# Gating and issue point of the four GpSimd-queue loads that bring in the last three x tiles

A Trainium2 kernel in Tile, reviewed for correctness before it was run.

## The reference

~~~python
import numpy as np
def setup_inputs():
    batch, m, k, n = 16, 512, 1024, 768
    return {
        "x": np.random.randn(batch, m, k).astype(np.float32),
        "weight": np.random.randn(k, n).astype(np.float32),
        "sub_value": np.random.randn(batch, m, n).astype(np.float32),
    }
def reference(x: np.ndarray, weight: np.ndarray, sub_value: np.ndarray) -> np.ndarray:
    return (np.matmul(x, weight) - sub_value).astype(np.float32)
import numpy as _np_drawn
_drawn = setup_inputs
def setup_inputs():
    _np_drawn.random.seed(147538502)
    return _drawn()
~~~

## The kernel before

This version failed with a semaphore race:

~~~text
SemaphoreRace: Pool (I-106) waits for semaphore $113 lane4 >= 49, which can be met part-way through SP (I-89) (incremented it to 48), SP (I-93) (incremented it to 64): on hardware the wait may pass before all of it has landed.
~~~

~~~python
from contextlib import ExitStack
import concourse.bass as bass
import concourse.tile as tile
from concourse import bass_utils, mybir
from concourse._compat import with_exitstack
from concourse.ordered_engine_set import OrderedEngineSet
P = 128
Q = 32
F32 = mybir.dt.float32
F16 = mybir.dt.float16
SEGMENTS = [(at, 8) for at in range(0, 64, 8)]
NX, NSO = 16, 32
N16, NXT, NPT, NPO = 4, 4, 2, 3
N16P, NXTP = 2, 1
TA = 2
CA = 2
LEAD_DVE = 7
LEAD_TURN = 5
EARLY = 4
PER = 6
HEAD = 3
ON_DVE = frozenset(range(10, 60, 6))
HEAD_SLOT = None
LOOP = (4, 6, 10)
TRANSFERS = [
    ('x', 0, 1), ('w', 0, 1), ('x', 1, 1), ('w', 1, 1), ('x', 2, 1), ('w', 2, 1),
    ('x', 3, 2), ('w', 3, 1), ('s', 0, 1), ('x', 5, 3), ('s', 1, 3), ('x', 8, 4),
    ('s', 4, 4), ('x', 12, 4), ('s', 8, 8), ('x', 16, 2), ('x', 18, 6), ('s', 16, 8),
    ('x', 24, 8), ('o', 0, 8), ('s', 24, 8), ('x', 32, 8), ('s', 32, 8), ('x', 40, 8),
    ('o', 8, 8), ('o', 16, 8), ('s', 40, 8), ('x', 48, 8), ('s', 48, 8), ('x', 56, 5), ('p', 61, 3),
    ('o', 24, 8), ('o', 32, 8), ('s', 56, 8), ('o', 40, 8), ('o', 48, 8), ('o', 56, 5),
    ('o', 61, 2), ('o', 63, 1),
]
PARTS = (116, 121), (0, 56), (121, 128), (56, 116)
class Queue:
    def __init__(self, nc, engine):
        self.nc, self.engine, self.ops, self.seen = nc, engine, [], {}
    def add(self, make, waits=(), then=None, always=False):
        need = []
        for sem, value in waits:
            if value > 0 and (always or self.seen.get(sem.name, 0) < value):
                self.seen[sem.name] = value
                need.append((sem, value))
        self.ops.append((make, need, then))
    def emit(self, ops, value=lambda sem, v: v, after=lambda sem: None):
        for make, need, then in ops:
            for sem, v in need[:-1]:
                self.engine.wait_ge(sem, value(sem, v))
                after(sem)
            ins = make()
            if need:
                sem, v = need[-1]
                ins.wait_op(sem, value(sem, v), "sem-ge")
                after(sem)
            if then:
                ins.then_inc(*then)
    def emit_loop(self, bodies):
        first, second = bodies[0], bodies[1]
        sems, firsts, steps = {}, {}, {}
        for one in bodies:
            assert [[s.name for s, _ in n] for _, n, _ in one] == [[s.name for s, _ in n] for _, n, _ in first]
        for make, need, then in first:
            for sem, v in need:
                sems[sem.name] = sem
                firsts.setdefault(sem.name, []).append(v)
        later = {}
        for make, need, then in second:
            for sem, v in need:
                later.setdefault(sem.name, []).append(v)
        grow = {s: later[s][0] - firsts[s][0] for s in firsts}
        for n, one in enumerate(bodies):
            at = {s: iter(v) for s, v in firsts.items()}
            for _, need, _ in one:
                for sem, v in need:
                    assert v == next(at[sem.name]) + n * grow[sem.name]
        for s, v in firsts.items():
            steps[s] = [b - a for a, b in zip(v, v[1:] + [v[0] + grow[s]])]
        regs = {s: self.engine.alloc_register(f"at_{s}") for s in sems}
        for s, r in regs.items():
            self.engine.reg_mov(r, firsts[s][0])
        left = {s: iter(v) for s, v in steps.items()}
        def after(sem):
            step = next(left[sem.name])
            if step:
                self.engine.reg_add(regs[sem.name], regs[sem.name], step)
        with self.nc.Fori(0, len(bodies), engines=OrderedEngineSet([self.engine.engine]), head_slot=HEAD_SLOT):
            self.emit(first, value=lambda sem, v: regs[sem.name], after=after)
@with_exitstack
def kernel_body(
    ctx: ExitStack,
    tc: tile.TileContext,
    x: bass.AP,
    weight: bass.AP,
    sub_value: bass.AP,
    out: bass.AP,
):
    nc = tc.nc
    x_flat = x.flatten_outer_dims()
    sub_flat = sub_value.flatten_outer_dims()
    out_flat = out.flatten_outer_dims()
    M_TOT, K = x_flat.shape
    _, N = weight.shape
    n_mt = M_TOT // P
    NS = N // 2
    KW = K // 2
    n_c = KW // P
    def view(flat, at, n):
        first, size = next(one for one in SEGMENTS if one[0] <= at < sum(one))
        assert at + n <= first + size
        rows = flat[first * P : (first + size) * P].rearrange("(p j) c -> p j c", p=P, j=size)
        return rows[:, at - first : at - first + n]
    w_c = weight.rearrange("(c p r) n -> c p r n", p=P, r=2)
    section = ctx.enter_context(ExitStack())
    section.enter_context(tc.tile_critical(no_gpsimd_drain=True))
    def sbuf(name, shape, dtype):
        return ctx.enter_context(nc.sbuf_tensor(name, shape, dtype)).ap()
    def psum(name, shape, dtype):
        return ctx.enter_context(nc.psum_tensor(name, shape, dtype)).ap()
    ident = sbuf("ident", [P, P], F32)
    ones = sbuf("ones", [P, Q], F32)
    along = sbuf("along", [P, Q], F32)
    across = sbuf("across", [P, Q], F32)
    w_sb = sbuf("w_sb", [P, n_c, 2, N], F16)
    x_ring = sbuf("x_ring", [P, NX, K], F32)
    so_ring = sbuf("so_ring", [P, NSO, N], F32)
    x16_b = sbuf("x16_b", [P, N16, K], F16)
    xt_b = sbuf("xt_b", [P, NXT, K], F16)
    x16p_b = sbuf("x16p_b", [P, N16P, 2, K], F16)
    xtp_b = sbuf("xtp_b", [P, NXTP, 2, K], F16)
    idle_w = sbuf("idle_w", [P, P], F16)
    stub = sbuf("stub", [P, 2], F16)
    mark = sbuf("mark", [P, 1], F32)
    idle_x = sbuf("idle_x", [P, 512], F16)
    pt_b = psum("pt_b", [P, NPT, K], F16)
    po_b = psum("po_b", [P, NPO, 2, 512], F32)
    counter = {}
    for name in ("ident", "idle", "w", "cast", "evac", "pair", "turn", "mul", "finish"):
        counter[name] = tc.alloc_semaphore(name)
    so_far = dict.fromkeys(counter, 0)
    def count(name):
        so_far[name] += 1
        return (counter[name], 1)
    sp, pe = Queue(nc, nc.sync), Queue(nc, nc.tensor)
    act, dve, pool = Queue(nc, nc.scalar), Queue(nc, nc.vector), Queue(nc, nc.gpsimd)
    pool.add(lambda: nc.gpsimd.memset(idle_w, 0.0), then=count("idle"))
    pool.add(lambda: nc.gpsimd.memset(idle_x, 0.0), then=count("idle"))
    dve.add(lambda: nc.vector.memset(ones, 1.0), then=count("ident"))
    dve.add(lambda: nc.vector.memset(ident, 0.0), then=count("ident"))
    dve.add(lambda: nc.vector.tensor_tensor_scan(
        out=along, data0=ones, data1=ones, initial=0.0, op0=mybir.AluOpType.mult, op1=mybir.AluOpType.add,
    ), waits=[(counter["ident"], 1)], then=count("ident"))
    dve.add(lambda: nc.vector.transpose(across, along), waits=[(counter["ident"], 3)], then=count("ident"))
    for a in range(P // Q):
        here = slice(a * Q, (a + 1) * Q)
        dve.add(lambda here=here: nc.vector.tensor_tensor(
            out=ident[here, here], in0=along[here], in1=across[here], op=mybir.AluOpType.is_equal,
        ), waits=[(counter["ident"], 4)], then=count("ident"))
    made = so_far["ident"]
    ready = (counter["pair"], counter["evac"])
    def loaded_matmul(out, weights, moving, start, stop):
        with nc.discard():
            full = nc.tensor.matmul(out, weights, moving, start=start, stop=stop).ins
        return nc.tensor.add_instruction(mybir.InstMatmult(
            name=nc.get_next_instruction_name(), engine=full.engine, ins=list(full.ins), outs=list(full.outs),
            start_tensor_calc=full.start_tensor_calc, stop_tensor_calc=full.stop_tensor_calc,
            tile_size=full.tile_size, tile_position=full.tile_position, ldweights=False,
        ))
    landed = {}
    cast_at, evac_at, pair_at, turn_at, mul_at, finish_at, w_at = {}, {}, {}, {}, {}, {}, {}
    slot = {}
    used = dict.fromkeys(("x16", "xt", "x16p", "xtp", "pt", "po"), 0)
    holder = {}
    def take(pool_name, n, mi):
        b = used[pool_name] % n
        used[pool_name] += 1
        slot[pool_name, mi] = b
        before = holder.get((pool_name, b))
        holder[pool_name, b] = mi
        return b, before
    todo = list(TRANSFERS)
    done = {"w": set(), "x": set(), "s": set(), "o": set(), "cast": set(), "finish": set()}
    staged = {}
    lanes = []
    of_x, of_s, of_o = {}, {}, {}
    known = set()
    def lane(tag):
        for one in lanes:
            if one["tags"] <= known:
                break
        else:
            one = {"sem": tc.alloc_semaphore(f"lane{len(lanes)}"), "value": 0, "tags": set()}
            lanes.append(one)
        one["value"] += 16
        one["tags"].add(tag)
        return one["sem"], one["value"]
    def issue():
        nonlocal known
        while todo:
            kind, at, n = todo[0]
            span = set(range(at, at + n))
            old = {t - NX if kind in "xp" else t - NSO for t in span}
            need, by = {
                "w": (set(), "o"),
                "x": ({t for t in old if t >= 0}, "cast"),
                "p": (old, "cast"),
                "s": ({t for t in old if t >= 0}, "o"),
                "o": (span, "finish"),
            }[kind]
            if not need <= done[by]:
                return
            todo.pop(0)
            done["x" if kind == "p" else kind] |= span
            if kind == "p":
                here, there = x_ring[:, at % NX : at % NX + n], view(x_flat, at, n)
                sem, value = landed["x", at - 1][0]
                waits, parts = [(counter["cast"], max(cast_at[t] for t in need)), (sem, value - 15)], []
                for low, high in PARTS:
                    sem = tc.alloc_semaphore(f"part{low}")
                    pool.add(lambda low=low, high=high, here=here, there=there: nc.gpsimd.dma_start(
                        out=here[low:high], in_=there[low:high], max_dma_last_dim=2 * n * K,
                    ), waits, (sem, 16))
                    parts.append((sem, 16))
                for t in span:
                    landed["x", t] = parts
                continue
            if kind == "w":
                first = NSO - 2 * (n_c - at)
                st = so_ring[:, first : first + 2]
                sem, value = lane((kind, at))
                sp.add(lambda st=st, at=at: nc.sync.dma_start(out=st, in_=w_c[at]), then=(sem, 16))
                for r in range(2):
                    dve.add(
                        lambda at=at, r=r, st=st: nc.vector.tensor_copy(out=w_sb[:, at, r], in_=st[:, r]),
                        waits=[(sem, value)], then=count("w"),
                    )
                    staged[first + r] = so_far["w"]
                w_at[at] = so_far["w"]
                continue
            ring, size, flat = {
                "x": (x_ring, NX, x_flat), "s": (so_ring, NSO, sub_flat), "o": (so_ring, NSO, out_flat)
            }[kind]
            here = ring[:, at % size : at % size + n]
            there = view(flat, at, n)
            waits = []
            if kind == "x" and need:
                waits.append((counter["cast"], max(cast_at[t] for t in need)))
                last = max(need, key=lambda t: cast_at[t])
                known |= {tag for t, tag in of_x.items() if t in cast_at and cast_at[t] <= cast_at[last]}
            if kind == "s":
                for t in need:
                    waits += landed["o", t]
                    known.add(of_o[t])
                for t in span:
                    if t % NSO in staged:
                        waits.append((counter["w"], staged.pop(t % NSO)))
                        known |= {("w", c) for c in w_at if w_at[c] <= waits[-1][1]}
            if kind == "o":
                waits.append((counter["finish"], max(finish_at[t] for t in need)))
                known |= {of_s[t] for t in finish_at if finish_at[t] <= max(finish_at[u] for u in need)}
            sem, value = lane((kind, at))
            for t in span:
                landed[kind, t] = [(sem, value)]
                {"x": of_x, "s": of_s, "o": of_o}[kind][t] = (kind, at)
            if kind == "o":
                here, there = there, here
            sp.add(lambda here=here, there=there: nc.sync.dma_start(out=here, in_=there), waits, (sem, 16))
    def cast(mi):
        assert mi in done["x"]
        done["cast"].add(mi)
        x_in = x_ring[:, mi % NX]
        first = mi - mi % 2
        waits = list(landed["x", mi])
        if first in ON_DVE:
            if mi == first:
                b, before = take("x16p", N16P, mi)
                if before is not None:
                    waits.append((counter["pair"], pair_at[before]))
            to = x16p_b[:, slot["x16p", first], mi - first]
        else:
            b, before = take("x16", N16, mi)
            if before is not None:
                waits.append((counter["turn"], turn_at[before]))
            to = x16_b[:, b]
        act.add(lambda: nc.scalar.copy(out=to, in_=x_in), waits, count("cast"))
        cast_at[mi] = so_far["cast"]
        issue()
    def transposes(mi):
        def one(c):
            def f():
                waits = []
                if c == 0:
                    b, before = take("pt", NPT, mi)
                    waits.append((counter["cast"], cast_at[mi]))
                    if before is not None:
                        waits.append((counter["evac"], evac_at[before]))
                b = slot["pt", mi]
                words = pt_b[:, b].bitcast(F32)[:, c * P : (c + 1) * P]
                from_ = x16_b[:, slot["x16", mi]].bitcast(F32)[:, c * P : (c + 1) * P]
                last = c == n_c - 1
                pe.add(lambda: nc.tensor.transpose(words, from_, ident), waits, count("turn") if last else None)
                if last:
                    turn_at[mi] = so_far["turn"]
                    waits = [(counter["turn"], turn_at[mi])]
                    if mi - mi % 2 == EARLY:
                        if mi == EARLY:
                            take("xtp", NXTP, mi)
                        to = xtp_b[:, slot["xtp", EARLY], mi - EARLY]
                    else:
                        d, before = take("xt", NXT, mi)
                        if before is not None:
                            waits.append((counter["mul"], mul_at[before]))
                        to = xt_b[:, d]
                    act.add(lambda: nc.scalar.copy(out=to, in_=pt_b[:, b]), waits, count("evac"))
                    evac_at[mi] = so_far["evac"]
            return f
        return [one(c) for c in range(n_c)]
    def transposes_dve(mi):
        x16 = x16p_b[:, slot["x16p", mi]].bitcast(F32).rearrange("p j (c q) -> p (j c) q", c=n_c)
        blocks = [(a, b) for a in range(P // Q) for b in range(P // Q)]
        def one(n, a, b):
            def f():
                waits = []
                if n == 0:
                    d, before = take("xtp", NXTP, mi)
                    waits.append((counter["cast"], cast_at[mi + 1]))
                    if before is not None:
                        waits.append((counter["mul"], mul_at[before + 1]))
                xt = xtp_b[:, slot["xtp", mi]].bitcast(F32).rearrange("p j (c m) -> p (j c) m", c=n_c)
                last = n == len(blocks) - 1
                dve.add(lambda: nc.vector.transpose(
                    xt[b * Q : (b + 1) * Q, :, a * Q : (a + 1) * Q],
                    x16[a * Q : (a + 1) * Q, :, b * Q : (b + 1) * Q],
                ), waits, count("pair") if last else None)
                if last:
                    pair_at[mi] = so_far["pair"]
            return f
        return [one(n, a, b) for n, (a, b) in enumerate(blocks)]
    def matmuls(mi, c):
        first = mi - mi % 2
        on_dve = first in ON_DVE or first == EARLY
        waits = []
        if c == 0:
            b, before = take("po", NPO, mi)
            if on_dve:
                waits.append((counter["pair"], pair_at[first]))
            if not on_dve:
                waits.append((counter["evac"], evac_at[mi]))
            elif mi == first:
                waits.append((counter["evac"], evac_at[mi + 1 if mi == EARLY else mi - 1]))
            if before is not None:
                waits.append((counter["finish"], finish_at[before]))
        if mi < HEAD:
            waits.append((counter["w"], w_at[c]))
        xt = xtp_b[:, slot["xtp", first], mi - first] if on_dve else xt_b[:, slot["xt", mi]]
        po = po_b[:, slot["po", mi]]
        for r in range(2):
            weights = xt[:, 2 * P * c + r : 2 * P * (c + 1) : 2]
            pe.add(lambda weights=weights: nc.tensor.ldweights(weights, tile_position=(0, 0)), [w for w in waits if w[0] in ready])
            waits = [w for w in waits if w[0] not in ready]
            for h in range(2):
                last = c == n_c - 1 and r == 1 and h == 1
                pe.add(lambda r=r, h=h, weights=weights: loaded_matmul(
                    po[:, h, :NS],
                    weights,
                    w_sb[:, c, r, h * NS : (h + 1) * NS],
                    start=(c == 0 and r == 0),
                    stop=(c == n_c - 1 and r == 1),
                ), waits, count("mul") if last else None)
                waits = []
        if c == n_c - 1:
            mul_at[mi] = so_far["mul"]
    def finish(mi):
        assert mi in done["s"]
        done["finish"].add(mi)
        o = so_ring[:, mi % NSO].rearrange("p (h n) -> p h n", h=2)
        po = po_b[:, slot["po", mi]]
        dve.add(lambda: nc.vector.tensor_tensor(
            out=o, in0=po[:, :, :NS], in1=o, op=mybir.AluOpType.subtract
        ), [*landed["s", mi], (counter["mul"], mul_at[mi])], count("finish"))
        finish_at[mi] = so_far["finish"]
        issue()
    issue()
    def idle(n):
        pe.add(lambda: nc.tensor.ldweights(idle_w, tile_position=(0, 0)), [(counter["idle"], 2)])
        for _ in range(n):
            pe.add(lambda: loaded_matmul(po_b[:, NPO - 1, 0], idle_w, idle_x, start=True, stop=True))
    def lead(mi):
        return LEAD_DVE if mi - mi % 2 in ON_DVE else TA + CA
    def transpose_tile(mi):
        for f in transposes(mi):
            f()
    idle(13)
    cast(0)
    pe.add(lambda: loaded_matmul(po_b[:, NPO - 1, 0], idle_w, idle_x, start=True, stop=True), [(counter["ident"], made)])
    transpose_tile(0)
    idle(5)
    matmuls(0, 0)
    cast(1)
    transpose_tile(1)
    idle(4)
    matmuls(0, 1)
    matmuls(1, 0)
    matmuls(1, 1)
    cast(2)
    transpose_tile(2)
    idle(3)
    matmuls(0, 2)
    matmuls(1, 2)
    for c in range(3):
        matmuls(2, c)
    cast(3)
    transpose_tile(3)
    for mi in range(HEAD):
        matmuls(mi, 3)
        finish(mi)
    cast(HEAD + 1)
    transpose_tile(HEAD + 1)
    ahead = HEAD + TA
    if EARLY is not None:
        cast(HEAD + 2)
        tr = transposes(HEAD + 2)
        for c in range(n_c):
            matmuls(HEAD, c)
            for f in tr[2 * c : 2 * c + 2] if c < 2 else []:
                f()
        finish(HEAD)
        ahead += 1
    if EARLY is not None:
        pool.add(lambda: nc.gpsimd.memset(mark, 0.0), [(counter["evac"], evac_at[EARLY + 1])], count("pair"))
        pair_at[EARLY] = so_far["pair"]
    for mi in range(ahead, n_mt):
        if mi - lead(mi) <= HEAD:
            cast(mi)
    waiting = []
    marks = {}
    for mi in range(HEAD + (EARLY is not None), n_mt):
        marks[mi] = len(pe.ops)
        if LOOP and mi >= LOOP[0] and (mi - LOOP[0]) % LOOP[1] == 0 and mi <= LOOP[0] + LOOP[1] * LOOP[2]:
            pe.seen.clear()
        t = mi + TA
        tr = transposes(t) if ahead <= t < n_mt and t - t % 2 not in ON_DVE else []
        for c in range(n_c):
            matmuls(mi, c)
            if tr:
                tr[c]()
        for t in range(max(mi, ahead), n_mt + 2 * (EARLY is not None)):
            if t - (lead(t) if t < n_mt else LEAD_DVE) == mi:
                cast(t) if t < n_mt else act.add(
                    lambda t=t: nc.scalar.copy(out=stub[:, t - n_mt : t - n_mt + 1], in_=ident[:, :1]), [(counter["ident"], made)], count("cast")
                )
        finish(mi)
        if mi + LEAD_TURN in ON_DVE:
            waiting += transposes_dve(mi + LEAD_TURN)
        for f in waiting[:PER]:
            f()
        del waiting[:PER]
    assert not todo
    marks[n_mt] = len(pe.ops)
    for q in (sp, pool, act, dve):
        q.emit(q.ops)
    first, size, times = LOOP
    pe.emit(pe.ops[: marks[first]])
    ends = [marks[first + size * n] for n in range(times + 1)]
    pe.emit_loop([pe.ops[a:b] for a, b in zip(ends, ends[1:])])
    pe.emit(pe.ops[ends[-1] :])
    left = [one for one in lanes if not one["tags"] <= known]
    last = next(one for one in left if of_o[n_mt - 1] in one["tags"])
    for one in left:
        if one is not last:
            nc.sync.wait_ge(one["sem"], one["value"])
    section.close()
    with tc.tile_critical(sync_engine=mybir.EngineType.SP, no_gpsimd_drain=True):
        nc.sync.wait_ge(last["sem"], last["value"])
_INS = ['x', 'weight', 'sub_value']
_OUTS = [((16, 512, 768), 'float32')]
def kernel(**inputs):
    import numpy as _np
    import concourse.bacc as _bacc
    import concourse.tile as _tile
    from concourse import mybir as _mybir
    from concourse.bass_utils import run_bass_kernel_spmd as _run
    nc = _bacc.Bacc("TRN2", target_bir_lowering=False, num_devices=1)
    arrays, args = {}, []
    for name in _INS:
        a = _np.ascontiguousarray(inputs[name])
        if a.dtype.kind in "iu":
            a = a.astype(_np.int64)
        arrays[f"in_{name}_dram"] = a
        args.append(nc.dram_tensor(f"in_{name}_dram", a.shape, _mybir.dt.from_np(a.dtype), kind="ExternalInput").ap())
    for i, (shape, dtype) in enumerate(_OUTS):
        dt = _mybir.dt.from_np(_np.dtype(dtype))
        args.append(nc.dram_tensor(f"out_{i}_dram", shape, dt, kind="ExternalOutput").ap())
    with _tile.TileContext(nc) as tc:
        kernel_body(tc, *args)
    r = _run(nc, [arrays], core_ids=[0])
    got = tuple(r.results[0][f"out_{i}_dram"] for i in range(len(_OUTS)))
    return got[0]
~~~

## The change

The last three x tiles (61 to 63) are loaded by four partition-sliced DMAs on the GpSimd queue, each with its own semaphore. The earlier version timed them by a part-way wait on a sync-queue lane semaphore, which the checker rejected. This version times them by the ScalarE cast counter instead: the loads are queued when tile 53 is cast and wait for that cast. That also covers the release of ring slots 13 to 15 by the casts of tiles 45 to 47.

~~~diff
--- before.py
+++ after.py
@@ -30,8 +30,9 @@
     ('o', 8, 8), ('o', 16, 8), ('s', 40, 8), ('x', 48, 8), ('s', 48, 8), ('x', 56, 5), ('p', 61, 3),
     ('o', 24, 8), ('o', 32, 8), ('s', 56, 8), ('o', 40, 8), ('o', 48, 8), ('o', 56, 5),
     ('o', 61, 2), ('o', 63, 1),
 ]
+PARTS_AFTER = 53
 PARTS = (116, 121), (0, 56), (121, 128), (56, 116)
 class Queue:
     def __init__(self, nc, engine):
         self.nc, self.engine, self.ops, self.seen = nc, engine, [], {}
@@ -182,8 +183,9 @@
     staged = {}
     lanes = []
     of_x, of_s, of_o = {}, {}, {}
     known = set()
+    later = {}
     def lane(tag):
         for one in lanes:
             if one["tags"] <= known:
                 break
@@ -211,18 +213,17 @@
             todo.pop(0)
             done["x" if kind == "p" else kind] |= span
             if kind == "p":
                 here, there = x_ring[:, at % NX : at % NX + n], view(x_flat, at, n)
-                sem, value = landed["x", at - 1][0]
-                waits, parts = [(counter["cast"], max(cast_at[t] for t in need)), (sem, value - 15)], []
-                for low, high in PARTS:
-                    sem = tc.alloc_semaphore(f"part{low}")
-                    pool.add(lambda low=low, high=high, here=here, there=there: nc.gpsimd.dma_start(
-                        out=here[low:high], in_=there[low:high], max_dma_last_dim=2 * n * K,
-                    ), waits, (sem, 16))
-                    parts.append((sem, 16))
+                parts = [(tc.alloc_semaphore(f"part{low}"), 16) for low, _ in PARTS]
                 for t in span:
                     landed["x", t] = parts
+                def own():
+                    for (low, high), part in zip(PARTS, parts):
+                        pool.add(lambda low=low, high=high: nc.gpsimd.dma_start(
+                            out=here[low:high], in_=there[low:high], max_dma_last_dim=2 * n * K,
+                        ), [(counter["cast"], cast_at[PARTS_AFTER])], part)
+                later[PARTS_AFTER] = own
                 continue
             if kind == "w":
                 first = NSO - 2 * (n_c - at)
                 st = so_ring[:, first : first + 2]
@@ -282,8 +283,9 @@
                 waits.append((counter["turn"], turn_at[before]))
             to = x16_b[:, b]
         act.add(lambda: nc.scalar.copy(out=to, in_=x_in), waits, count("cast"))
         cast_at[mi] = so_far["cast"]
+        later.pop(mi, lambda: None)()
         issue()
     def transposes(mi):
         def one(c):
             def f():
~~~

## The check

The check is the build for the chip, then a run in the instruction-level simulator with its race detector on. The run must end, and the outputs must be finite and agree with the reference within bounds. The ways it can end:

A. it passes
B. a data race: two accesses to the same memory (SBUF, PSUM or DRAM) that nothing orders, a PSUM bank conflict among them
C. a semaphore race: a wait that different increments can meet, or an increment or clear that is not ordered with a wait and can change what the wait sees
D. deadlock or hang: instructions wait on each other for ever, whether the build finds the cycle, the simulator stops, or the run times out
E. NaN or inf turns up in an output or on the way
F. wrong values: finite, but they differ from the reference by more than the check allows
G. a read of memory that was never written or still holds another tile's data, or an access out of bounds
H. the build refuses the kernel: no space, an operand or instruction that the hardware rules do not allow, or a check of the builder such as low-precision accumulation
I. the chip stops the program with an error

## The review, before the run

**Old fault.** The wait `(sem, value - 15)` on a lane is gone. The new wait is `(counter["cast"], cast_at[PARTS_AFTER])`. Only ScalarE increments `cast`, by one and in order, so no partial DMA count can meet it. The Trainium skill's DMA page says only a full count of 16 means the data has landed. The part semaphores are waited on at 16, one DMA each.

**Issue point and count.** Tile 52 is in `ON_DVE`, so `lead(53)` is 7 and `cast(53)` is traced at mi=46. By then tiles 0 to 50, 52 and 53 are cast, so `cast_at[53]` is 53. Tile 45 is cast at mi=41, 46 at 39 and 47 at 40. The wait therefore covers the release of x_ring slots 13 to 15. Tile 61 is cast at mi=57, after `own()` has run. The Pool queue holds only three memsets before these DMAs, so no cycle appears.

**Least trusted: what `own()` captures.** The old lambda froze its operands with `here=here, there=there`. The new one is `lambda low=low, high=high: nc.gpsimd.dma_start(out=here[low:high], in_=there[low:high], ...)`. `here`, `there` and `n` are now free variables of the `issue()` frame and are read when the Pool queue is emitted. What matters is whether that same `issue()` call rebinds them after the `continue`.

- `('p', 61, 3)` needs casts 45, 46 and 47. The last of these is `cast(45)` at mi=41, so the `issue()` inside that call pops it.
- The loop then sees `('o', 24, 8)`. Finishes 0 to 40 are done, so it is popped and rebinds `here` and `there`.
- `('o', 32, 8)` needs finishes 32 to 39, which are done, so it is popped.
- `('s', 56, 8)` needs `o` 24 to 31, which was just marked done, so it is popped.
- `('o', 40, 8)` needs finishes up to 47, so the call returns.

The frame is left with `here = so_ring[:, 24:32]`, `there = view(sub_flat, 56, 8)` and `n = 8`. Both sides have shape [128, 8, 768], so the build accepts the four DMAs. `parts` is not rebound, so the semaphores still look right.

**Effect on so_ring slots 24 to 31.** The four Pool DMAs now write sub_value tiles 56 to 63 there, ordered only after cast 53. Three other parties use those bytes:
- SP's `('o', 24, 8)` store reads them. SP's own s56 load waits for `landed["o", t]`, but Pool does not. Cast 53 depends on x48 and earlier DVE pair work, neither of which implies that store is complete.
- SP's `('s', 56, 8)` load writes the same bytes, with no semaphore between it and Pool. The DMA page says nothing orders DMAs from different queues except completion semaphores.
- DVE `finish(56)` and the finishes after it read and rewrite these slots in place. They wait for `landed["s", mi]`, the SP lane, and `mul`. Only `cast(61)` and later casts wait for the part semaphores.

These are unordered write/read and write/write pairs on SBUF, which the race detector should report.

**Effect on x_ring.** Slots 13 to 15 are never reloaded. `cast(61)` to `cast(63)` would read tiles 45 to 47, so output tiles 61 to 63 would be finite and wrong. The run reaches the race first.

**Checked and found safe.**
- `PARTS` covers partitions 0 to 127 exactly once.
- `later` in `emit_loop` is a separate local name.
- `Queue.add` drops the repeated cast wait on Pool's second to fourth DMA, which is sound within one queue.
- `max_dma_last_dim = 16384` exceeds the 6144-element row.
- `pair` is incremented by Pool once. DVE's first `pair` increment follows `finish(5)` and hence the matmuls that waited for Pool's.
- The PE loop, PSUM slots and numerics are untouched.

Chances: A 3%, B 84%, C 4%, D 1%, E 1%, F 5%, G 1%, H 1%, I 0%.

Forecast: B.

## The result

The version failed with a data race.

~~~text
RaceCondition: Single-core race (core 0)
WRITE(so_ring) without proper synchronization with prior op READ(so_ring) that updates lane1 to 48, but this WRITE only waited on lane1 >= 32. Both are SDMA packets (numbered per (queue, engine) ring, over the whole run, in the order their producers registered them): prior is packets on HWDGE queue of SP (qSPDynamicHW) engines 0,1,2,3,4,5,6,7,8,9,10,11,12,13,14,15 (#30 on engine 0); current is packets on SWDGE queue 0 (qPoolDynamic) engines 0,1,2,3,4 (#0 on engine 0): different DMA queues, and nothing but a waited semaphore orders packets across queues. Remedy: wait the earlier DMA's semaphore [cut]
Prior Instruction I-94 :  SP DMACopy wait:S[finish]>=32 out=[dt.float32@out_0_dram_set+2359296:[[6144, 128], [1, 6144]]] in=[dt.float32@so_ring_set+18432:[[24576, 128], [1, 6144]]] queue=qSPDynamicHW mode=Copy oob_is_err=True cce_op=AluOpType.bypass single_packet=False ant_dge_precooked=True  update:S[lane1]+=16
Current Instruction I-105 :  PL DMACopy wait:S[cast]>=53 out=[dt.float32@so_ring_set+2869248:[[24576, 5], [3072, 2], [1, 3072]]] in=[dt.float32@in_sub_value_dram_set+6217728:[[6144, 5], [3072, 2], [1, 3072]]] queue=qPoolDynamic mode=Copy oob_is_err=True cce_op=AluOpType.bypass single_packet=False ant_dge_precooked=False  update:S[part116]+=16
~~~

## The repair

A later version passed the same check. Against the failing version:

~~~diff
--- before.py
+++ after.py
@@ -217,7 +217,7 @@
                 parts = [(tc.alloc_semaphore(f"part{low}"), 16) for low, _ in PARTS]
                 for t in span:
                     landed["x", t] = parts
-                def own():
+                def own(here=here, there=there, n=n, parts=parts):
                     for (low, high), part in zip(PARTS, parts):
                         pool.add(lambda low=low, high=high: nc.gpsimd.dma_start(
                             out=here[low:high], in_=there[low:high], max_dma_last_dim=2 * n * K,
~~~

## Why

The fault is late binding in `own()`. The version before froze two operands in each lambda with `here=here, there=there`. The new lambda keeps only `low=low, high=high`, and `def own():` takes no arguments. `here`, `there` and `n` are therefore variables of the `issue()` frame that handled the `'p'` entry. They are read only when `make()` runs as the Pool queue is emitted, long after that frame has moved on.

**How the frame moves on.** `('p', 61, 3)` needs casts 45, 46 and 47. With `lead` 4 for tile 45 and 7 for tiles 46 and 47, these are traced at mi=41, 39 and 40. So the `issue()` inside `cast(45)`, at mi=41, pops the entry. At that point `here` is `x_ring[:, 13:16]`, `there` is the x view and `n` is 3.

The branch ends in `continue`, and the same call goes round its loop again. Finishes 0 to 40 are done, so `('o', 24, 8)` and `('o', 32, 8)` are popped. `('s', 56, 8)` needs stores 24 to 31, which have just been marked done, so it is popped too. `('o', 40, 8)` needs finishes up to 47, and the call returns. The frame is left with `here = so_ring[:, 24:32]`, `there = view(sub_flat, 56, 8)` and `n = 8`.

**The message shows these values.** I-105 waits for `S[cast]>=53` and updates `part116`, so it is the first of the four parts.
- Its output is `so_ring_set+2869248`. Partition 116 times 24576 is 2850816, and the remaining 18432 is 24 × 768, which is slot 24.
- Its input is `in_sub_value_dram_set+6217728`. That is 56 × 128 × 768 = 5505024 plus 116 × 6144 = 712704, which is sub_value tile 56 at row group 116.

I-105, meant to load its partitions of x tiles 61 to 63, loads those partitions of sub_value tiles 56 to 63 into so_ring.

I-94 is the `('o', 24, 8)` store. It reads so_ring from offset 18432, the same slots, and raises lane1 to 48. What Pool waited for implied only `lane1 >= 32`, so its write may overtake the store's read. SP's own reload of those slots waits for that store through `landed["o", t]`; the Pool DMA was never given that wait, because its wait was chosen for x_ring.

**The repair.** `def own(here=here, there=there, n=n, parts=parts):` evaluates the defaults when the `def` runs, before the `continue`. The inner lambdas then close over `own`'s own parameters, which nothing rebinds.
- `here` and `there` remove the race. Pool now writes x_ring slots 13 to 15, and cast 53 comes after casts 45 to 47 on ScalarE, so the existing wait fits.
- `n=n` sets `max_dma_last_dim` to 2 × 3 × 1024 in place of 2 × 8 × 1024. It decides how each row is cut, not which bytes the DMA names, so it is not what removes this race; the old lambda had left `n` free as well.
- `parts=parts` changes nothing here, since `parts` is assigned only in the `'p'` branch and `TRANSFERS` has one such entry.

This is a cure, not a silencing: no wait was added, and the DMAs now move the data they were meant to move. The later version passed with this line alone changed.

**Not settled.** Only the first report is shown. By the code, the other three parts, SP's `('s', 56, 8)` load and the first finishes from tile 56 on conflict over the same slots (the finishes of tiles 59 to 63 come after `cast(61)`, which waits for the parts), and outputs 61 to 63 would be computed from x tiles 45 to 47 (not run). Which earlier wait gave Pool its `lane1 >= 32` is not shown either.

## On a chip

Yes, it would do harm. By the code, x tiles 61 to 63 are never loaded, so their outputs would be wrong whatever the timing (not run on a chip). The stray loads into so_ring could also corrupt what the store sends out, since the Trainium skill's DMA page gives the completion semaphore as the ordering between DMAs, and Pool does not wait for the store's.

## The review in hindsight

The review was right in cause and letter. The deciding step was to ask whether the same `issue()` call rebinds the captured names "after the `continue`", and then to pop `('o', 24, 8)`, `('o', 32, 8)` and `('s', 56, 8)` with real finish counts. The result, `so_ring[:, 24:32]` and sub_value tile 56, matches the offsets in the tool's message, and the SP store it listed first is the prior access.

One line listed as safe appears to rest on a wrong unit: "`max_dma_last_dim = 16384` exceeds the 6144-element row". It took the limit to be in elements. The printed I-105 has each row cut as `[3072, 2], [1, 3072]`, which fits a limit in bytes: a row of 24576 bytes is over 16384. The unit was assumed, and `2 * n * K` against a float32 row of 4 × 3 × 1024 bytes for the intended transfer already hinted at half a row in bytes. The slip has no bearing on the race. The review also counted every finish after `finish(56)` among the unordered accesses; those of tiles 59 to 63 follow `cast(61)`, which waits for the parts.

## What to carry to other kernels

When a change moves the building of an instruction into a callback, list every name the callback reads and find each later assignment to it in the enclosing frame, including later rounds of the same loop after a `continue`. Names that are rebound before the callback runs, where the value at definition is the one meant, must be fixed there, for example as default arguments. A matching shape lets the wrong operand build without complaint, so check the tensor and offset that the emitted DMA would carry. When a race names a tensor the instruction was never meant to touch, suspect the operand before adding a wait.
